# A change to a kernel

A Trainium2 kernel in raw Bass. Each change is traced through the code before it is run; then its result is given, and at the end why.

## The inputs

From the reference program:

~~~python
D_MODEL = 1024
BATCH = 1
SEQ = 1024
DEPTH = 1
DEC_BATCH = 8
DEC_SEQ = 1
PAST_LEN = 1024
PAGE_SIZE = 128
NSA_HEADS = 8
NSA_KV_HEADS = 2
HEAD_DIM = 64
NSA_GROUP = NSA_HEADS // NSA_KV_HEADS
NSA_WIDTH = NSA_HEADS * HEAD_DIM
KV_WIDTH = NSA_KV_HEADS * HEAD_DIM
CMP_BLOCK = 32
SLC_BLOCK = 64
SLC_TOPN = 16
WINDOW = 512
QUERY_BLOCK = 128
ATTN_SCALE = HEAD_DIM ** -0.5
RET_HEADS = 8
RET_KDIM = 64
RET_VDIM = 64
RET_WIDTH = RET_HEADS * RET_VDIM
RET_CHUNK = 128
ROPE_BASE = 10000.0
REL_BUCKETS = 32
REL_MAX_DIST = 1024
EPS = 1e-6
MIX_WIDTH = NSA_WIDTH + RET_WIDTH
SPLIT_WIDTHS = (NSA_WIDTH, KV_WIDTH, KV_WIDTH, KV_WIDTH, KV_WIDTH, KV_WIDTH, KV_WIDTH,
                3 * NSA_HEADS, NSA_WIDTH, RET_HEADS * RET_KDIM, RET_HEADS * RET_KDIM, RET_WIDTH, RET_WIDTH)
IN_WIDTH = sum(SPLIT_WIDTHS)
SPLIT_POINTS = tuple(int(v) for v in np.cumsum(SPLIT_WIDTHS)[:-1])
kernel_name = 'hybrid_nsa_retention_step'
_drawn_inputs = setup_inputs
def setup_inputs(seed: int = 0) -> dict:
    key = jax.random.key(seed)
    ks = jax.random.split(key, 24)
    n_pages = PAST_LEN // PAGE_SIZE
    n_phys = (DEC_BATCH * n_pages * 5) // 4
    win_buf = min(WINDOW, PAST_LEN)
    nrm = lambda k, shape, scale: jax.random.normal(k, shape, jnp.float32) * scale
    pool = (n_phys, PAGE_SIZE, NSA_KV_HEADS, HEAD_DIM)
    flat_in = CMP_BLOCK * HEAD_DIM
    return {
        'x_prompt': nrm(ks[0], (BATCH, SEQ, D_MODEL), 1.0),
        'x_sample': nrm(ks[1], (DEC_BATCH, DEC_SEQ, D_MODEL), 1.0),
        'cache_cmp_k': nrm(ks[2], pool, 1.0),
        'cache_cmp_v': nrm(ks[3], pool, 1.0),
        'cache_slc_k': nrm(ks[4], pool, 1.0),
        'cache_slc_v': nrm(ks[5], pool, 1.0),
        'cache_win_k': nrm(ks[6], (DEC_BATCH, win_buf, NSA_KV_HEADS, HEAD_DIM), 1.0),
        'cache_win_v': nrm(ks[7], (DEC_BATCH, win_buf, NSA_KV_HEADS, HEAD_DIM), 1.0),
        'state_ret': nrm(ks[8], (DEC_BATCH, RET_HEADS, RET_KDIM, RET_VDIM), 1.0),
        'page_table': jax.random.permutation(ks[9], n_phys)[:DEC_BATCH * n_pages].reshape(DEC_BATCH, n_pages).astype(jnp.int32),
        'norm_g': 1.0 + nrm(ks[10], (D_MODEL,), 0.02),
        'w_in': nrm(ks[11], (D_MODEL, IN_WIDTH), D_MODEL ** -0.5),
        'q_norm_g': 1.0 + nrm(ks[12], (HEAD_DIM,), 0.02),
        'k_norm_g': 1.0 + nrm(ks[13], (HEAD_DIM,), 0.02),
        'cmp_pe_k': nrm(ks[14], (CMP_BLOCK, HEAD_DIM), 0.1),
        'cmp_w1_k': nrm(ks[15], (flat_in, HEAD_DIM), flat_in ** -0.5),
        'cmp_w2_k': nrm(ks[16], (HEAD_DIM, HEAD_DIM), HEAD_DIM ** -0.5),
        'cmp_pe_v': nrm(ks[17], (CMP_BLOCK, HEAD_DIM), 0.1),
        'cmp_w1_v': nrm(ks[18], (flat_in, HEAD_DIM), flat_in ** -0.5),
        'cmp_w2_v': nrm(ks[19], (HEAD_DIM, HEAD_DIM), HEAD_DIM ** -0.5),
        'rel_bias': nrm(ks[20], (REL_BUCKETS, NSA_HEADS), 0.5),
        'ret_gn_g': 1.0 + nrm(ks[21], (RET_WIDTH,), 0.02),
        'w_out': nrm(ks[22], (MIX_WIDTH, D_MODEL), MIX_WIDTH ** -0.5),
    }
def setup_inputs(seed=0):
    import zlib
    import numpy as np
    out = dict(_drawn_inputs(seed))
    spreads = {}
    factors = {'cache_slc_k': 6.616,
     'cache_slc_v': 5.36,
     'q_norm_g': 8.0,
     'k_norm_g': 2.808,
     'cmp_pe_k': 8.0,
     'cmp_pe_v': 6.726,
     'rel_bias': 2.704,
     'ret_gn_g': 7.542}
    for name, (base, spread) in spreads.items():
        noise = np.random.default_rng([zlib.crc32(name.encode()), seed]).standard_normal(out[name].shape)
        drawn = base * np.exp(spread * noise) if base else spread * noise
        out[name] = jnp.asarray(drawn.astype(out[name].dtype))
    for name, factor in factors.items():
        out[name] = (out[name] * factor).astype(out[name].dtype)
    return out
~~~

## The kernel

This version passes the check below. Parts that the changes do not touch are left out, as marked.

~~~python
import math
from contextlib import ExitStack
import numpy as np
import concourse.bass as bass
from concourse import mybir
from concourse.alu_op_type import AluOpType as ALU
ACT = mybir.ActivationFunctionType
AX = mybir.AxisListType.X
F32 = mybir.dt.float32
F32R = mybir.dt.float32r
I32 = mybir.dt.int32
P = 128
D = 1024
T = 1024
TT = T // P
# ... lines 16 to 18 left out
KT = D // P
H, HKV, G, HD = 8, 2, 4, 64
# ... lines 21 to 28 left out
GROUPS = [("qr", C_QR, 512), ("kr", C_KR, 512), ("vr", C_VR, 512), ("zr", C_ZR, 512),
          ("zn", C_ZN, 512), ("wg", C_WG, 280), ("kv", C_KV, 512), ("q", C_Q, 512)]
KIND = [g[0] for g in GROUPS]
# ... lines 32 to 50 left out
def view(ap, *dims):
    return bass.AP(ap.tensor, ap.offset, [list(ap.ap[0])] + [list(d) for d in dims])
# ... lines 53 to 58 left out
        self.engine, self.semaphore, self.n = engine, semaphore, 0
# ... lines 60 to 267 left out
def project(nc, s, io):
    m = Memory(nc, s.k_region)
    rope = m.put("rope", [P, 2, NT, HD])
    dec = m.put("decay", [P, H, P])
# ... lines 272 to 277 left out
    scd = m.put("scores", [P, H, P])
# ... lines 279 to 282 left out
    vr = Memory(nc, s.kct_region).put("v_ret", [P, 2, 512])
# ... lines 284 to 291 left out
    G_ = {k: KIND.index(k) for k in KIND}
    kind_of = lambda i: KIND[i // NT]
# ... lines 294 to 298 left out
    with ExitStack() as ctx:
# ... lines 300 to 306 left out
        r_turned, r_qt, r_qdt, r_scored, r_scd = (
            sem("r_turned"), sem("r_qt"), sem("r_qdt"), sem("r_scored"), sem("r_scd"))
        r_kd, r_faded, v_copied, r_out, r_grown, r_state = (
            sem("r_kd"), sem("r_faded"), sem("v_copied"), sem("r_out"), sem("r_grown"), sem("r_state"))
# ... lines 311 to 317 left out
        v_steps, a_steps = sem("p_v_steps"), sem("p_a_steps")
# ... lines 319 to 322 left out
        def _(sp):
# ... lines 324 to 330 left out
            sp.dma_start(dec[:], io["c_dec"].rearrange("p (h i) -> p h i", h=H)).then_inc(tables_in, 16)
# ... lines 332 to 339 left out
            for g in range(NG):
                if g + 1 < NG:
                    load_w(g + 1)
                for t in range(NT):
                    i, kind, slot, n = g * NT + t, KIND[g], (g * NT + t) % 2, rows_of(t)
# ... lines 345 to 356 left out
                    if kind == "vr" and t == TT:
                        sp.wait_ge(v_copied, NT)
                        sp.dma_start(io["ret_rows"][2], vr[0:B, t % 2, :]).then_inc(rows_in, 16)
                        sp.wait_ge(r_state, TT)
# ... lines 361 to 390 left out
        def _(pool):
# ... lines 392 to 399 left out
            for g in range(NG):
                for t in range(NT):
                    i, kind, n = g * NT + t, KIND[g], rows_of(t)
# ... lines 403 to 406 left out
                    if kind == "vr":
# ... lines 408 to 415 left out
                        if t >= 1:
                            c = t - 1
                            if c >= 1:
                                pool.wait_ge(r_state, c)
# ... lines 420 to 432 left out
        def _(act):
# ... lines 434 to 443 left out
            def evac(i):
                kind, t = kind_of(i), i % NT
                n, ps = rows_of(t), s.ps[0:rows_of(t), i % 3, :]
                if kind == "vr":
# ... lines 448 to 450 left out
                    nc.scalar.activation(vr[0:n, t % 2, :], ps, ACT.Copy).then_inc(v_copied, 1)
# ... lines 452 to 512 left out
            for g in range(NG):
                for t in range(NT):
# ... lines 515 to 517 left out
                    if KIND[g] == "vr" and t < TT:
                        act.wait_ge(r_turned, t + 1)
                        if t >= 1:
                            act.wait_ge(r_scored, 2 * t)
# ... lines 522 to 526 left out
                    if KIND[g] == "vr" and t >= 1:
# ... lines 528 to 536 left out
        def _(dve):
# ... lines 538 to 544 left out
            def evac(i):
# ... lines 546 to 564 left out
                if kind == "vr":
                    dve.wait_ge(v_copied, t + 1)
# ... lines 567 to 592 left out
                    own.sync()
                    nc.vector.tensor_scalar(s.stat[0:n, 8:8 + heads], s.stat[0:n, 0:heads], 1.0 / HD, EPS,
                                            ALU.mult, ALU.add).then_inc(k_mean, 1)
                    dve.wait_ge(k_root, ni + 1)
                    if kind == "q":
                        if t >= 2:
                            dve.wait_ge(k_turned, turns_before(kind, t - 1))
                        if t < TT:
                            ins = nc.vector.tensor_tensor(view(qd[0:n, i % 2, :], [P, H], [HD, 2], [1, HD]), view(ps, [HD, H], [0, 2], [1, HD]),
                                                          view(s.stat[0:n, 8:9], [1, H], [0, 2], [0, HD]), ALU.mult)
                            own.step(ins)
                        else:
                            for h in range(HKV):
                                ins = nc.vector.tensor_tensor(view(qd[0:n, i % 2, HD * h:HD * h + 1], [P, G], [1, HD]),
                                                              view(ps[:, G * HD * h:G * HD * h + 1], [HD, G], [1, HD]),
                                                              view(s.stat[0:n, 8 + G * h:9 + G * h], [1, G], [0, HD]), ALU.mult)
                                own.step(ins)
                    else:
                        src, dst = (0, 0) if kind == "wg" else (2 * KVW, 2 * KVW)
                        dve.wait_ge(k_copied, t + 1 if kind == "wg" else NT + t + 1)
                        if stored[i][i % 2]:
                            dve.wait_ge(st_stored[i % 2], 16 * stored[i][i % 2])
                        if kind == "wg" and t >= 2:
                            dve.wait_ge(k_turned, turns_before(kind, t - 1))
                        if kind == "kv":
                            dve.wait_ge(k_turned, turns_before(kind, t - 1) if t else NT)
                        for h in range(HKV):
                            ins = nc.vector.scalar_tensor_tensor(
                                s.st[0:n, i % 2, dst + HD * h:dst + HD * h + HD], ps[:, src + HD * h:src + HD * h + HD],
                                s.stat[0:n, 8 + h:9 + h], kgain[0:n, :], ALU.mult, ALU.mult)
                            own.step(ins)
                            if t < TT:
                                if h == 0 and ni >= 1:
                                    dve.wait_ge(k_turned, turns_before(kind, t))
                                own.step(nc.vector.scalar_tensor_tensor(
                                    view(s.sq[0:n, 256 + P * h:257 + P * h], [HD, 2], [1, HD]), view(ps[:, src + HD * h:src + HD * h + 1], [0, 2], [1, HD]),
                                    s.stat[0:n, 8 + h:9 + h], view(kgain[0:n, :], [0, 2], [1, HD]), ALU.mult, ALU.mult))
                    own.sync()
                    dve.sem_inc(k_norm, 1)
                    dve.sem_inc(free, 1)
            def post(i):
                kind, t = kind_of(i), i % NT
                cols = slice(P * t, P * t + P)
                hi = {"wg": t, "kv": NT + t, "q": 2 * NT + 2 * t}[kind]
                if kind in ("wg", "kv"):
                    br = 1 if kind == "wg" else 0
                    if kind == "kv" and t < TT:
                        dve.wait_ge(k_turned, turns_before(kind, t) + 1)
                        for j in range(2):
                            own.step(nc.vector.tensor_tensor(
                                view(s.kct[:, j, 4 * t:4 * t + 1], [1, 4], [32, 32]), view(s.ps[:, 3, P * j:P * j + 1], [32, 4], [1, 32]),
                                view(pet[:, j, :], [0, 4], [1, 32]), ALU.add))
                        own.sync()
                    dve.wait_ge(k_high, hi + 1)
                    if t < TT:
                        bank = view(s.ps[:, 3 if kind == "wg" else 4, :], [P, 2], [1, P])
                        nc.vector.tensor_tensor(s.kl[:, br, :, cols], bank, f32(s.kh[:, br, :, cols]),
                                                ALU.subtract).then_inc(k_low, 1)
                    else:
                        dve.sem_inc(k_low, 1)
                if kind == "q":
                    for half in range(2):
                        dve.wait_ge(k_high, hi + half + 1)
                        if t < TT:
                            to = s.qs[HD:P, 4 * half:4 * half + 4, cols]
                            nc.vector.scalar_tensor_tensor(to, view(s.ps[HD:P, 3 + half, :], [P, 4], [1, P]), s.gain[HD:P, 0:1],
                                                           f32(to), ALU.mult, ALU.subtract).then_inc(k_low, 1)
                        else:
                            dve.sem_inc(k_low, 1)
            own.step(nc.vector.memset(s.stat[:], 0.0))
            own.sync()
            dve.wait_ge(tables_in, 144)
            for g in range(NG):
                for t in range(NT):
                    i = g * NT + t
                    if t == TT and g + 1 < NG:
                        split_w(g + 1)
                    if KIND[g] == "vr" and t < TT:
                        dve.wait_ge(r_turned, t + 1)
                        if t >= 2:
# ... lines 673 to 686 stand in the diff
                            at = slice(HD * e, HD * e + HD)
                            ins = nc.vector.tensor_tensor(state[at, e:H:2, :], faded[at, e:H:2, :],
                                                          view(s.ps[at, 3, HD * e:HD * e + 1], [P, 4], [1, HD]), ALU.add)
# ... lines 690 to 695 stand in the diff
                        post(i - 1)
            post(n_idx - 1)
            own.sync()
            dve.wait_ge(k_low, 4 * NT)
        @block.tensor
        def _(pe):
            def proj(i, some=range(KT)):
                g, t = i // NT, i % NT
                n, w = rows_of(t), GROUPS[g][2]
                if i >= 3 and some[0] == 0:
                    pe.wait_ge(bank_free[i % 3], (i - 3) // 3 + 1)
                for k in some:
                    if t == 0 and g >= 1:
                        pe.wait_ge(w_low, KT * (g - 1) + k + 1)
                    rows = slice(P * t, P * t + n)
                    out = s.ps[0:n, i % 3, 0:w]
                    nc.tensor.matmul(out, s.xh[:, k, rows], s.wh[:, k, 0:w], start=(k == 0), stop=False)
                    nc.tensor.matmul(out, s.xh[:, k, rows], s.wl[:, k, 0:w], start=False, stop=False)
                    ins = nc.tensor.matmul(out, s.xl[:, k, rows], s.wh[:, k, 0:w], start=False, stop=(k == KT - 1))
                    if t == TT and k < KT - 1:
                        ins.then_inc(w_used, 1)
                if some[-1] < KT - 1:
                    return
                if t == TT:
                    ins.then_inc(w_used, 1)
                    pe.wait_ge(w_used, KT * (g + 1))
                    pe.sem_inc(projected, 1)
                else:
                    ins.then_inc(projected, 1)
            def turn_ret(t):
                pe.wait_ge(rot_added, 2 * NT)
                if t >= 1:
                    if t >= 2:
                        pe.wait_ge(r_state, t - 1)
                    pe.wait_ge(r_qdt, t)
                    pe.wait_ge(r_qt, 3 * t)
                for bank, src in ((3, s.qr), (4, s.kr)):
                    for j in range(4):
                        last = nc.tensor.transpose(s.ps[:, bank, P * j:P * j + P], src[:, t, P * j:P * j + P], s.ident[:])
                last.then_inc(r_turned, 1)
            def score(t):
                pe.wait_ge(r_qt, 3 * (t + 1))
                if t >= 1:
                    pe.wait_ge(r_scd, 2 * t)
                else:
                    pe.wait_ge(state_set, 4)
                for e in range(2):
                    for j in range(4):
                        last = nc.tensor.matmul(s.ps[:, 5 + e, P * j:P * j + P], ktz[:, 2 * j + e, :], qt[:, j, :], start=True, stop=True)
                    last.then_inc(r_scored, 1)
            def out_ret(c):
                pe.wait_ge(v_copied, c + 1)
                pe.wait_ge(r_scd, 2 * (c + 1))
                pe.wait_ge(r_qdt, c + 1)
                if c >= 1:
                    pe.wait_ge(r_state, c)
                    pe.wait_ge(cen_ready, c)
                for h in range(H):
                    out = s.ps[:, 7, HD * h:HD * h + HD]
                    nc.tensor.matmul(out, scd[:, h, :], vr[:, c % 2, HD * h:HD * h + HD], start=True, stop=False)
# ... lines 756 to 761 stand in the diff
                for j in range(4):
                    last = nc.tensor.matmul(s.ps[:, 3, P * j:P * j + P], kd[:, P * j:P * j + P], vr[:, c % 2, P * j:P * j + P],
                                            start=True, stop=True)
                last.then_inc(r_grown, 1)
            def post(i):
                kind, t = kind_of(i), i % NT
                n = rows_of(t)
                st = s.st[0:n, i % 2, :]
                one = s.ident[0:n, 0:n]
                pe.wait_ge(k_norm, norm_index(kind, t) + 1)
                low_before = {"wg": t, "kv": NT + t, "q": 2 * NT + 2 * t}[kind]
                if low_before:
                    pe.wait_ge(k_low, low_before)
                def doubled(bank, at, src):
                    return nc.tensor.transpose(s.ps[:, bank, at:at + P], src, one)
                if kind == "wg":
                    if t < TT:
                        for h in range(HKV):
                            last = doubled(3, P * h, s.sq[:, 256 + P * h:256 + P * h + P])
                    else:
                        last = nc.tensor.transpose(s.ps[:, 3, 0:B], st[:, 0:KVW], one)
                    last.then_inc(k_turned, 1)
                if kind == "kv":
                    for j in range(2):
                        last = nc.tensor.transpose(s.ps[:, 3, P * j:P * j + n], st[:, KVW * j:KVW * j + KVW], one)
                    last.then_inc(k_turned, 1)
                    if t < TT:
                        for h in range(HKV):
                            last = doubled(4, P * h, s.sq[:, 256 + P * h:256 + P * h + P])
                    else:
                        last = nc.tensor.transpose(s.ps[:, 4, 0:B], st[:, 2 * KVW:3 * KVW], one)
                    last.then_inc(k_turned, 1)
                if kind == "q":
                    if t < TT:
                        for half in range(2):
                            for j in range(4):
                                last = doubled(3 + half, P * j, qd[:, i % 2, P * (4 * half + j):P * (4 * half + j) + P])
                            last.then_inc(k_turned, 1)
                    else:
                        for j in range(G):
                            last = nc.tensor.transpose(s.ps[:, 3, B * j:B * j + B], qd[0:n, i % 2, P * j:P * j + P], one)
                            if j % 2:
                                last.then_inc(k_turned, 1)
# ... lines 805 to 820 stand in the diff
                    post(i - 1)
            post(n_idx - 1)
def retention_norm(nc, s, dve, own, cen, n, bank, out_sem, out_value, free_sem, free_value, cen_ready, gn_sq, gn_mean):
    heads = lambda ap: view(ap, [HD, H], [1, HD])
    dve.wait_ge(out_sem, out_value)
    if free_value >= 1:
        dve.wait_ge(free_sem, free_value)
    own.step(nc.vector.tensor_reduce(s.stat[0:n, 0:H], heads(bank[0:n]), AX, ALU.add))
    own.sync()
    own.step(nc.vector.tensor_scalar(s.stat[0:n, 16:24], s.stat[0:n, 0:H], 1.0 / HD, None, ALU.mult))
    own.sync()
    nc.vector.tensor_tensor(heads(cen[0:n, 0:1]), heads(bank[0:n]), view(s.stat[0:n, 16:17], [1, H], [0, HD]),
                            ALU.subtract).then_inc(cen_ready, 1)
    dve.wait_ge(gn_sq, out_value)
    own.step(nc.vector.tensor_reduce(s.stat[0:n, 0:H], heads(s.sq[0:n, 0:1]), AX, ALU.add))
    own.sync()
    nc.vector.tensor_scalar(s.stat[0:n, 8:16], s.stat[0:n, 0:H], 1.0 / HD, EPS, ALU.mult, ALU.add).then_inc(gn_mean, 1)
SAMPLE = [0, 4, 1, 5, 2, 6, 3, 7]
SLOTS = 5
SP_PAGES, ACT_PAGES, POOL_PAGES = range(0, 3), range(3, 6), range(6, 8)
def persistent_compressed(nc, s):
    m = Memory(nc, s.kct_region)
    s.ck_h = m.put("ck_high", [P, HKV, NBP], F32R)
    s.ck_l = m.put("ck_low", [P, HKV, NBP], F32R)
    s.cv_bd = m.put("cv_blocks", [P, HKV, G, HD])
    s.cks = m.put("ck_sample", [P, NBS])
    s.cvs = m.put("cv_sample", [P, 2, KVW])
    s.d_region = m.at
    s.pages = Memory(nc, SB_END).put("page_row", [1, B * PAGES], I32)
    s.short = Memory(nc, s.rq_region + 4 * H * T).put("bias_short", [P, H, 2 * NBP])
    m.at = s.x_region
    s.raw_at = m.at
    s.raw = m.put("w_out_raw", [P, KT, 512])
    s.kraw = m.put("keys_raw", [P, 2, PAGES + 4, P])
    s.after_kraw = m.at
    s.w_first = [nc.alloc_semaphore(name=f"o_w_in{k}") for k in range(KT)]
    s.k_first = [nc.alloc_semaphore(name=f"d_keys_first{b}") for b in range(2)]
def compress(nc, s, io):
    m = Memory(nc, s.x_region)
    w1 = m.put("w1_blocks", [P, 2, CB, P])
    w2 = m.put("w2_blocks", [P, 2, P])
    kcs = m.put("kcs", [P, CB, NBS])
    raw = m.put("raw_pages", [P, SLOTS, PAGES, P])
    hid = m.put("hidden", [P, 2, NBS + NBP])
    pet = m.put("pe_t2", [P, 2, CB])
    kgain = m.put("k_gain2", [P, HD])
    pages = s.pages
    sq = m.put("c_squares", [P, KVW])
    nat = m.put("ck_natural", [P, KVW])
    dup = m.put("ck_doubled", [P, HKV, 2, HD])
    stat = m.put("c_stats", [P, 16])
    cvd = m.put("cv_blocks_first", [P, HKV, G, HD])
    ckh = m.put("ck_high_first", [P, HKV, NBP], F32R)
    cks0 = m.put("ck_sample_first", [P, NBS])
    cvs0 = m.put("cv_sample_first", [P, 2, KVW])
    relx = m.put("rel_bias_masked2", [33, H])
    hot = m.put("one_hot2", [33, NBP * P])
    assert m.at <= SB_END, m.at
    pool_dram = [c.rearrange("n t h d -> n t (h d)") for c in (io["cache_cmp_k"], io["cache_cmp_v"])]
    with ExitStack() as ctx:
        sem = s.semaphore
        raw_in_pool = [sem(f"c_raw_in_pool{b}") for b in range(SLOTS)]
        consts_in, codes_in, table_in, zeroed = sem("c_consts_in"), sem("c_codes_in"), sem("page_table_in"), sem("c_zeroed")
        raw_in = [sem(f"c_raw_in{b}") for b in range(SLOTS)]
        turned, evacuated, first_out, prompt_out, silu_out = sem("c_turned"), sem("c_evacuated"), sem("c_first_out"), sem("c_prompt_out"), sem("c_silu")
        second_out, squared, meaned, rooted = sem("c_second_out"), sem("c_squared"), sem("c_meaned"), sem("c_rooted")
        normed, key_turned, key_kept, value_kept = sem("c_normed"), sem("c_key_turned"), sem("c_key_kept"), sem("c_value_kept")
        key_high = sem("c_key_high")
        small_in, mask_set, short_out, short_kept = sem("a_small_in"), sem("c_mask_set"), sem("short_out"), sem("short_kept")
        v_steps, a_steps = sem("c_v_steps"), sem("c_a_steps")
        block = ctx.enter_context(nc.Block())
        OUT_BANK = [6, 7, 5]
        tiles = [(P * j, P) for j in range(2)] + [(NBS, NBP)]
        def load_pages(engine, u, some, loaded=raw_in):
            kv, b = u // B, u % B
            if u == 0:
                engine.wait_ge(table_in, 16)
            if u >= SLOTS:
                engine.wait_ge(turned, 2 * (u - SLOTS + 1))
            for p in some:
# ... lines 901 to 943 left out
        def _(act):
            own = Chain(act, a_steps)
            for kv in range(2):
# ... lines 947 to 953 left out
                for j, (_, n) in enumerate(tiles):
# ... lines 955 to 959 left out
                    elif j < 2:
# ... lines 961 to 1094 left out
def attend_prompt(nc, s, io):
# ... lines 1096 to 1154 left out
    bank = lambda *key: s.ps[:, BANKS[turn_of[key] % 3], :]
    turned_to = lambda *key: sum(1 for q in range(turn_of[key] + 1) if ring[q][0][1] != "sum")
    with ExitStack() as ctx:
# ... lines 1158 to 1363 left out
        def _(pe):
# ... lines 1365 to 1369 left out
            def score(u):
                t, br, h, n = units[u]
                if u >= 2:
                    pe.wait_ge(biased, u - 1)
                q = lambda h: s.qs[:, h, P * t:P * t + P]
                b0 = 2 * (u % 2)
                if br == "c":
                    for h in range(H):
                        out = s.ps[:, b0, NBP * h:NBP * h + NBP]
                        nc.tensor.matmul(out, q(h), s.ck_h[:, h // G, :], start=True, stop=False)
                        last = nc.tensor.matmul(out, q(h), s.ck_l[:, h // G, :], start=False, stop=True)
                    last.then_inc(scored, 1)
                    return
                j, k0 = (0, 0) if br == "f" else (1, P * (t + 1 - n))
                masked = br == "w" and P * n > WIN
                if masked and h == 0:
                    pe.wait_ge(edge_kept, 2)
                for c in range(0, P * n, 512):
                    w = min(512, P * n - c)
                    out = s.ps[:, b0 + c // 512, 0:w]
                    nc.tensor.matmul(out, q(h), s.kh[:, j, h // G, k0 + c:k0 + c + w], start=True, stop=False)
                    last = nc.tensor.matmul(out, q(h), s.kl[:, j, h // G, k0 + c:k0 + c + w], start=False, stop=not (masked and c == 0))
                    if masked and c == 0:
                        nc.tensor.matmul(out[:, 0:P], one[:], edge_r[:], start=False, stop=True)
                last.then_inc(scored, 1)
# ... lines 1395 to 1438 left out
            for i in range(n_u + 1):
                if i < n_u:
                    score(i)
# ... lines 1442 to 1451 left out
def finish(nc, s, io):
# ... lines 1453 to 1492 left out
    both = m.put("halves_to_one", [P, R_])
# ... lines 1494 to 1516 left out
    bank = lambda *key: s.ps[:, 4 + turn_of[key] % 2, :]
    with ExitStack() as ctx:
# ... lines 1519 to 1896 left out
        def _(pe):
# ... lines 1898 to 1913 left out
            def score(pair):
                for b in (2 * pair, 2 * pair + 1):
                    pe.wait_ge(taken_a, taken_by(turn_of["k", b, 1]))
                    pe.wait_ge(taken_v, taken_by(turn_of["k", b, 2]))
                for part in range(3):
                    for b in (2 * pair, 2 * pair + 1):
                        half = slice(32 * (b % 2), 32 * (b % 2) + 32)
                        last = nc.tensor.matmul(s.ps[half, part, :], qb[:, SAMPLE[b], half], ktr[:, b % 2, 512 * part:512 * part + 512],
                                                start=(pair == 0), stop=(pair == B // 2 - 1))
                last.then_inc(scored, 1)
# ... lines 1924 to 1936 left out
            def proj(i):
                t, g = i // 2, i % 2
                n, cols = rows_of(t), slice(512 * g, 512 * g + 512)
                if i >= 2:
                    pe.wait_ge(added, i - 1)
                pe.wait_ge(taken_v, taken_by(turn_of["y", t, 1]))
                for k in range(KT):
                    if t == 0:
                        pe.wait_ge(w_low, KT * g + k + 1)
                    to = s.ps[0:n, 6 + g, :]
                    nc.tensor.matmul(to, yh[:, t % 2, k, 0:n], wh[:, k, cols], start=(k == 0), stop=False)
                    nc.tensor.matmul(to, yh[:, t % 2, k, 0:n], wl[:, k, cols], start=False, stop=False)
                    last = nc.tensor.matmul(to, yl[:, t % 2, k, 0:n], wh[:, k, cols], start=False, stop=(k == KT - 1))
                last.then_inc(projected, 1)
# ... lines 1951 to 1990 left out
            score(0)
            for i in range(LAST):
                if i % 2 and i // 2 + 1 < TT:
                    turn_y(i // 2 + 1)
                proj(i)
                if i in (2, 4, 6):
                    score(i // 2)
# ... lines 1998 to 2013 left out
            proj(LAST)
            proj(LAST + 1)
# ... lines 2016 to 2019 left out
    with nc.psum_tensor("ps", [P, 8, 512], F32) as ps:
        s.ps = ps
# ... lines 2022 to 2036 left out
def constants():
# ... lines 2038 to 2048 left out
    dec = np.where(diff >= 0, np.exp(np.maximum(diff, 0)[None] * log_g[:, None, None]), 0.0) * scale
    c["c_dec"] = dec.transpose(1, 0, 2).reshape(P, -1)
# ... lines 2051 to 2115 left out
~~~

## The check

Each version is built for the chip and then run in the instruction-level simulator with its race detector on. The run must end, and the outputs must be finite and agree with the reference within bounds. A version can fail by a data race, a semaphore race, a deadlock, NaN or inf, wrong values, a read of memory that it has not written, or a refusal by the build. The simulator fills memory that was never written with NaN and refuses most reads of bytes that still belong to an earlier tile.

## Change 1, to the kernel above

~~~diff
--- before.py
+++ after.py
@@ -673,14 +673,8 @@
                             dve.wait_ge(r_out, t - 1)
                         dve.wait_ge(r_qt, 3 * t + 1)
                         nc.vector.tensor_tensor(qdt[:, t % 2, :, :], view(s.ps[:, 3, :], [P, 4], [1, P]), qdec[:], ALU.mult).then_inc(r_qdt, 1)
-                    if KIND[g] == "vr" and t < TT:
-                        if t >= 1:
-                            dve.wait_ge(r_out, t)
-                        for e in range(2):
-                            dve.wait_ge(r_scored, 2 * t + e + 1)
-                            nc.vector.tensor_tensor(scd[:, e:H:2, :], view(s.ps[:, 5 + e, :], [P, 4], [1, P]),
-                                                    dec[:, e:H:2, :], ALU.mult).then_inc(r_scd, 1)
                     if KIND[g] == "vr" and t >= 1:
+                        dve.wait_ge(r_out, t)
                         dve.wait_ge(r_grown, t)
                         dve.wait_ge(r_faded, t)
                         for e in range(2):
@@ -690,6 +684,12 @@
                             own.step(ins)
                         own.sync()
                         dve.sem_inc(r_state, 1)
+                    if KIND[g] == "vr" and t < TT:
+                        for e in range(2):
+                            dve.wait_ge(r_scored, 2 * t + e + 1)
+                            nc.vector.tensor_tensor(scd[:, e:H:2, :], view(s.ps[:, 5 + e, :], [P, 4], [1, P]),
+                                                    dec[:, e:H:2, :], ALU.mult).then_inc(r_scd, 1)
+                    if KIND[g] == "vr" and t >= 1:
                         retention_norm(nc, s, dve, own, cen, P, s.ps[:, 7, :], r_out, t, gn_done, t - 1, cen_ready, gn_sq, gn_mean)
                     evac(i)
                     if i >= 1 and post_evac_kind(i - 1):
@@ -756,6 +756,9 @@
                     last = nc.tensor.matmul(out, qdt[:, c % 2, h // 2, :], state[:, h, :], start=False, stop=True)
                 last.then_inc(r_out, 1)
             def grow(c):
+                pe.wait_ge(v_copied, c + 1)
+                if c >= 1:
+                    pe.wait_ge(r_state, c)
                 pe.wait_ge(r_kd, c + 1)
                 if c + 1 < TT:
                     pe.wait_ge(r_qdt, c + 2)
@@ -805,16 +808,22 @@
             for i in range(n_idx):
                 kind, t = kind_of(i), i % NT
                 if kind == "vr":
-                    if t < TT:
+                    if t == 0:
+                        proj(i, range(0, 5))
                         turn_ret(t)
-                        proj(i, range(0, 3))
+                        proj(i, range(5, KT))
                         score(t)
+                    elif t < TT:
+                        turn_ret(t)
+                        proj(i, range(0, 5))
+                        score(t)
+                    else:
+                        proj(i)
                     if t >= 1:
+                        grow(t - 1)
                         out_ret(t - 1)
-                        if t < TT:
-                            proj(i, range(3, 5))
-                        grow(t - 1)
-                    proj(i, range(KT) if t == TT else range(5 if t else 3, KT))
+                    if 0 < t < TT:
+                        proj(i, range(5, KT))
                 else:
                     proj(i)
                 if i >= 1 and post_evac_kind(i - 1):
~~~

### Trace

**1. The hunks, in order.**
- DVE hunk 1: the `scd` block (banks 5 and 6, `dec`, `r_scd`) leaves its place before the state update. Its `r_out >= t` wait moves to the head of the state update (bank 3, `faded`, `state`, `r_state`).
- DVE hunk 2: the `scd` block returns after `dve.sem_inc(r_state, 1)` without an `r_out` wait of its own. `retention_norm` (bank 7, `cen_ready`) follows under its own `if`.
- PE hunk 3: `grow(c)` gains waits `v_copied >= c + 1` and, for c >= 1, `r_state >= c`.
- PE hunk 4: for t = 0, part of the projection precedes `turn_ret`. For 0 < t < 8 the order is turn, proj 0..4, score, grow, out, proj 5..7. For t = 8 it is proj, grow, out. Banks are i%3, 3, 4, 5, 6 and 7.

**2. Is `scd` overwritten while `out_ret` reads it?**
`out_ret(c)` reads `scd[:, h, :]` and ends with `last.then_inc(r_out, 1)`.
- t = 0: DVE writes the first `scd`, with no earlier reader.
- t = 1: the state block waits `r_out >= 1`, so `out_ret(0)` is complete. Only then does the queue reach the new `scd` write.
- t = 7: it waits `r_out >= 7`, which is `out_ret(6)`.

Both blocks run for every t from 1 to 7, so the moved wait still stands in front of each overwrite. At t = 8 there is no `scd` write.

**3. Can DVE and PE wait on each other?**
Middle trip t = 4, PE side:
- `turn_ret(4)` waits `r_state >= 3`, `r_qdt >= 4`, `r_qt >= 12`, all from trips up to 3.
- `score(4)` waits `r_qt >= 15` and `r_scd >= 8`. The eight increments are those of DVE trips 0..3.
- `grow(3)` waits `v_copied >= 4`, `r_state >= 3`, `r_kd >= 4`, `r_qdt >= 5`.
- `out_ret(3)` waits `v_copied >= 4`, `r_scd >= 8`, `r_qdt >= 4`, `r_state >= 3`, `cen_ready >= 3`.

On DVE, `qdt` of trip 4 needs `r_turned >= 5`, `r_out >= 3` and `r_qt >= 13`, none of which needs `grow(3)`. It gives `r_qdt = 5`. DVE then waits `r_out >= 4`, `r_grown >= 4`, `r_faded >= 4`. PE supplies the first two without needing `scd` of trip 4, whose two increments are first required by `score(5)` and `out_ret(4)`. No circle forms.

For `r_faded`, the printed Pool wait is `pool.wait_ge(r_state, c)` with c = t - 1 = 3, met by DVE trip 3. The rest of Pool's block is left out. Nothing printed makes it wait on `r_out` of the same chunk.

**4. First trip.**
t = 0, i = 18: `proj(18, range(0, 5))` waits `bank_free[0] >= 6`, the evacuation of i = 15. It also waits `w_low >= KT * (g - 1) + k + 1`, for g = 2 values 9..13, from `split_w(2)` at the end of group 1. DVE passes both before its own wait on `r_turned >= 1`. So placing the projection before `turn_ret(0)` cannot hold it up. `turn_ret(0)` waits `rot_added >= 18`, which depends on groups 0 and 1. `range(5, KT)` starts at 5, so the bank wait is not repeated. It reaches k = 7 and increments `projected` once.

**5. Last trip.**
t = 8, i = 26: `proj(i)` needs `bank_free[2] >= 23 // 3 + 1 = 8`, from i = 23, which is `vr` trip 5. DVE enters this trip with `split_w(3)`, whose code is left out. The `w_used` increments for the group come from this same projection. The new place makes them earlier than before, and the projection needs nothing from DVE trip 8. Then `grow(7)` needs `r_state >= 7` and `r_kd >= 8`, skipping the `r_qdt` wait. `out_ret(7)` needs `r_scd >= 16`, given by trip 7. DVE then meets `r_out >= 8` and `r_grown >= 8`. The tail drains.

**6. Bank 3: does the earlier `grow` trample transposed queries or an unread sum?**
At t = 4, `turn_ret(4)` fills bank 3. DVE reads it for `qdt` after `r_qt >= 13`, the first ACT count of that trip, and `grow(3)` waits `r_qdt >= 5`. PE has also passed `score(4)`, which took all 15 `r_qt` counts, so the ACT reads are finished. The preceding sum of `grow(2)` was read before `r_state = 3`, which `turn_ret(4)` waited for.

At t = 8 no turn occurs. Bank 3 still holds `grow(6)`, and formerly `out_ret(7)` stood ahead with its `r_state >= 7`. That cover has moved behind `grow`, but the added `pe.wait_ge(r_state, c)` with c = 7 replaces it. Likewise `v_copied >= 8` covers `vr[:, 1]`.

The next bank 3 write, `turn_ret(t + 1)`, waits `r_state >= t`. This closes the read side.

**7. State and `qdt`.**
`out_ret(c)` reads `state[:, h, :]`, and DVE now could reach its add after `r_grown` while `out_ret` has not run, because `grow` no longer follows it. The new `dve.wait_ge(r_out, t)` before the add prevents this, also at t = 8. The add waits `r_faded >= t`, so Pool has finished reading the old state. The rewrite of `faded` is behind Pool's `r_state >= c`.

`qdt` slot t%2 was last read by `out_ret(t - 2)`, and the retained `r_out >= t - 1` covers that.

**8. The `vr` slot: could ACT overwrite it while the later `out_ret` still reads?**
ACT writes `vr[0:n, t % 2, :]`, and the lines holding its slot wait are left out. Suppose that wait were on `r_grown`: it would no longer include `out_ret`. At t = 3 the old reader is `out_ret(1)`, on PE trip 2. ACT has passed `act.wait_ge(r_turned, t + 1)` with 4, from transposes issued in PE trip 3. The Trainium skill's tensor engine page states that matmuls complete in program order, and a transpose is a matmul, so `out_ret(1)` is done. An `r_state` or `r_out` wait would cover it directly.

At t = 8 there is no `r_turned` wait, but slot 0 was last read in PE trip 7 by `out_ret(6)`. The copied data comes from `proj(26)`, which PE issues after that. `out_ret(7)`, now later than the projection, uses slot 1. No overlap under any of these waits.

**9. Banks 5, 6, 7 and the open projection group.**
`score(t)` overwrites banks 5 and 6 only after `r_scd >= 2 * t`, so the later `scd` read on DVE is still protected. `out_ret(c)` enters bank 7 after `cen_ready >= c`, raised by the subtract that is the last bank 7 reader for the previous chunk.

The projection stays open in bank i%3 across matmuls with `start=True` in banks 3 to 7. The Trainium skill's PSUM page limits the clearing to the bank containing the output, so k = 0..4 sums survive until k = 5..7. Each head in bank 7 opens and closes its pair in turn. `grow` writes a different bank and does not split a pair.

**10. `retention_norm` and semaphore ownership.**
Its arguments are unchanged and its `r_out >= t` is already met. `own.sync()` after the state adds precedes both later blocks, and the `scd` operations touch neither `state` nor `stat`. For ACT, whether its squares stand before or after `evac(i)`, neither order closes a loop: `cen_ready` of trip t needs `score(t)` and `out_ret(t - 1)`, both issued before the tail of `proj(i)`. `r_scd`, `r_state`, `r_out` and `r_grown` keep one printed producer engine each, with the same totals 16, 8, 8, 8.

**11. Weighing.**
The riskiest access is the DVE state add, which `r_grown` alone no longer orders behind `out_ret`. `dve.wait_ge(r_out, t)` closes it. Next is `grow(7)` on bank 3, closed by `pe.wait_ge(r_state, c)`. No shapes, operands or values change. The residual doubt is in the unprinted Pool and ACT waits. The forecast is that the run ends with the same values.

Verdict before the run: it passes the check (chance of passing: 91 in 100).

### Result

The version passed the check. It also gave the right result on a Trainium2 chip.

## Why change 1 passed

A near version failed with a data race:

~~~text
PsumBankConflict: PSUM bank conflict (core 0): PE WRITE(ps) and the earlier DVE READ(ps) both use PSUM bank 3, partitions 0-31, and nothing orders them: the earlier instruction is DVE instruction #187 and engine PE is only synchronized with DVE instructions through #186.
Prior Instruction I-1815 : DVE TensorTensor wait:S[r_faded]>=7 out=[dt.float32@state_490_set:[[512, 64], [128, 4], [1, 64]]] in=[dt.float32@state_faded_491_set:[[512, 64], [128, 4], [1, 64]], dt.float32@ps_set+1536:[[4096, 64], [128, 4], [1, 64]]] op=AluOpType.add  update:S[p_v_steps]++1
[cut]
~~~

From that version to this one:

~~~diff
--- before.py
+++ after.py
@@ -758,4 +758,6 @@
             def grow(c):
                 pe.wait_ge(v_copied, c + 1)
+                if c >= 1:
+                    pe.wait_ge(r_state, c)
                 pe.wait_ge(r_kd, c + 1)
                 if c + 1 < TT:
~~~

The easiest place to break is the last trip, t = 8. `proj(i)` is followed by `grow(7)`, which writes `s.ps[:, 3, ...]`. DVE reads that bank in the state add of trip 7, which consumes `grow(6)`'s sums.

For t = 2 to 7, `turn_ret(t)` has already waited `r_state >= t - 1` on PE. At t = 8 there is no turn, and `out_ret(7)`, which carries its own `r_state` wait, now follows `grow(7)`. The `r_qdt` wait is also skipped, because `c + 1 < TT` is false. Only `if c >= 1: pe.wait_ge(r_state, c)` inside `grow`, with c = 7, puts the write behind `dve.sem_inc(r_state, 1)` of trip 7.

The near version lacks exactly those two lines. Its message names PE WRITE against DVE READ in bank 3. The reader is an add into `state` with `wait:S[r_faded]>=7`, so it belongs to trip 7. PE was synchronized only through #186, likely the `qdt` multiply behind `grow(6)`'s `r_qdt >= 8`. The message does not print the writer, which is likely `grow(7)`.

The rule that an unordered pair of accesses by two engines in one bank and quadrant is refused comes from the message. The Trainium skill's PSUM page makes such an overlap by two engines a hardware error when both access the same bank and quadrant at once. The chip run of this version gave the right result.

The trace in hindsight. The forecast was right. Step 6 decided it: it named t = 8, the missing turn, the wait lost with `out_ret(7)`, and the added `r_state >= 7`. Step 11 ranked this place second, behind the state add guarded by `dve.wait_ge(r_out, t)`; no run shows that one removed. One sentence of step 10 is false at t = 8: it puts `out_ret(t - 1)` before the tail of `proj(i)` and names `score(t)`, but there all of `proj(26)` precedes `out_ret(7)` and no `score(8)` runs. The verdict does not hang on it, since `proj(26)` needs nothing from DVE trip 8. Step 8 rested on left-out ACT lines, including where `evac` stands against the `r_turned` wait. Steps 3, 5 and 10 left parts of Pool, `split_w` and ACT unseen. The pass settles that these close no deadlock and leave no reported race in this version. Step 6's closing wait, `turn_ret(t + 1)`, does not exist after `grow(7)`; the later bank 3 writers there are the `post` transposes.

To carry over. When a PE routine that writes a PSUM bank is moved ahead of another routine, list the waits the other one supplied, and check the last trip separately, where the loop's usual guard (here `turn_ret`) does not run.
